# Mixer scheduling rework: deferred value-channel convolutions, one scan pipeline over all chunks, retimed delayed work

A Trainium2 kernel in Tile, reviewed for correctness before it was run.

## The reference

~~~python
import jax, jax.numpy as jnp
from jax import lax
import numpy as np
D_MODEL = 1024
BATCH = 1
SEQ = 1024
DEPTH = 1
D_MIX = D_MODEL
D_CONV = D_MIX // 2
CONV_GROUPS = 8
CONV_GROUP_DIM = D_CONV // CONV_GROUPS
CONV_WIDTH = 3
GDN_HEADS = 4
GDN_HEAD_DIM = (D_MIX - D_CONV) // GDN_HEADS
GDN_WIDTH = GDN_HEADS * GDN_HEAD_DIM
GDN_CONV_WIDTH = 4
GDN_CHUNK = 64
D_FF = 2816
NORM_EPS = 1e-6
D_IN_PROJ = 3 * D_CONV + 4 * GDN_WIDTH + 2 * GDN_HEADS
kernel_name = 'hybrid_conv_gdn_macaron'
def rmsnorm(x, w, eps=NORM_EPS):
    xf = x.astype(jnp.float32)
    y = xf * lax.rsqrt(jnp.mean(xf * xf, axis=-1, keepdims=True) + eps)
    return (y * w.astype(jnp.float32)).astype(x.dtype)
def l2norm(x, eps=NORM_EPS):
    return x * lax.rsqrt(jnp.sum(x * x, axis=-1, keepdims=True) + eps)
def swiglu_ffn(x, w_in, w_out):
    gate, up = jnp.split(x @ w_in, 2, axis=-1)
    return (jax.nn.silu(gate) * up) @ w_out
def causal_depthwise_conv(x, w):
    K, C = w.shape
    return lax.conv_general_dilated(
        x, w[:, None, :].astype(x.dtype), window_strides=(1,), padding=[(K - 1, 0)],
        dimension_numbers=('NWC', 'WIO', 'NWC'), feature_group_count=C)
def short_conv_mixer(b_gate, c_gate, h, conv_w, out_gain):
    y = b_gate * causal_depthwise_conv(c_gate * h, conv_w)
    bsz, t, _ = y.shape
    y = rmsnorm(y.reshape(bsz, t, CONV_GROUPS, CONV_GROUP_DIM),
                out_gain.reshape(CONV_GROUPS, CONV_GROUP_DIM))
    return y.reshape(bsz, t, D_CONV)
def gated_delta_rule_chunked(q, k, v, g, beta):
    bsz, t, nh, dk = q.shape
    dv = v.shape[-1]
    c = GDN_CHUNK
    n = t // c
    q = q * (dk ** -0.5)
    to_chunks = lambda a: a.reshape(bsz, n, c, nh, a.shape[-1]).transpose(0, 3, 1, 2, 4)
    q, k, v = to_chunks(q), to_chunks(k), to_chunks(v)
    beta = beta.reshape(bsz, n, c, nh).transpose(0, 3, 1, 2)
    g = jnp.cumsum(g.reshape(bsz, n, c, nh).transpose(0, 3, 1, 2), axis=-1)
    k_beta = k * beta[..., None]
    v_beta = v * beta[..., None]
    causal = jnp.tril(jnp.ones((c, c), dtype=bool))
    strict = jnp.tril(jnp.ones((c, c), dtype=bool), -1)
    gdiff = g[..., :, None] - g[..., None, :]
    decay = jnp.exp(jnp.where(causal, gdiff, -jnp.inf))
    lower = jnp.where(strict, jnp.einsum('bhncd,bhnsd->bhncs', k_beta, k) * decay, 0.0)
    rhs = jnp.concatenate([v_beta, k_beta * jnp.exp(g)[..., None]], axis=-1)
    sol = lax.linalg.triangular_solve(lower, rhs, left_side=True, lower=True, unit_diagonal=True)
    u, w = sol[..., :dv], sol[..., dv:]
    attn_intra = jnp.where(causal, jnp.einsum('bhncd,bhnsd->bhncs', q, k) * decay, 0.0)
    q_dec = q * jnp.exp(g)[..., None]
    k_dec = k * jnp.exp(g[..., -1:] - g)[..., None]
    g_last = jnp.exp(g[..., -1])
    xs = tuple(jnp.moveaxis(a, 2, 0) for a in (q_dec, k_dec, u, w, attn_intra, g_last))
    def step(state, inp):
        q_c, k_c, u_c, w_c, a_c, gl = inp
        v_new = u_c - jnp.einsum('bhck,bhkv->bhcv', w_c, state)
        o_c = jnp.einsum('bhck,bhkv->bhcv', q_c, state) + jnp.einsum('bhcs,bhsv->bhcv', a_c, v_new)
        state = state * gl[..., None, None] + jnp.einsum('bhck,bhcv->bhkv', k_c, v_new)
        return state, o_c
    s0 = jnp.zeros((bsz, nh, dk, dv), jnp.float32)
    _, o = lax.scan(step, s0, xs)
    return o.transpose(1, 0, 3, 2, 4).reshape(bsz, t, nh, dv)
def gated_deltanet_mixer(q, k, v, z, b, a, conv_w, A_log, dt_bias, norm_w):
    bsz, t, _ = q.shape
    qkv = jax.nn.silu(causal_depthwise_conv(jnp.concatenate([q, k, v], axis=-1), conv_w))
    q, k, v = jnp.split(qkv.astype(jnp.float32), 3, axis=-1)
    heads = lambda a_: a_.reshape(bsz, t, GDN_HEADS, GDN_HEAD_DIM)
    q, k, v = l2norm(heads(q)), l2norm(heads(k)), heads(v)
    beta = jax.nn.sigmoid(b.astype(jnp.float32))
    g = -jnp.exp(A_log.astype(jnp.float32)) * jax.nn.softplus(a.astype(jnp.float32) + dt_bias.astype(jnp.float32))
    o = gated_delta_rule_chunked(q, k, v, g, beta)
    o = rmsnorm(o, norm_w) * jax.nn.silu(heads(z).astype(jnp.float32))
    return o.reshape(bsz, t, GDN_WIDTH).astype(z.dtype)
def setup_inputs(seed: int = 0) -> dict:
    key = jax.random.key(seed)
    ks = jax.random.split(key, 20)
    nrm = lambda k_, shape, fan_in: jax.random.normal(k_, shape, jnp.float32) * (fan_in ** -0.5)
    gain = lambda k_, shape: 1.0 + 0.05 * jax.random.normal(k_, shape, jnp.float32)
    L = DEPTH
    return {
        'x': jax.random.normal(ks[0], (BATCH, SEQ, D_MODEL), jnp.float32),
        'ffn1_norm': gain(ks[1], (L, D_MODEL)),
        'ffn1_w_in': nrm(ks[2], (L, D_MODEL, 2 * D_FF), D_MODEL),
        'ffn1_w_out': nrm(ks[3], (L, D_FF, D_MODEL), D_FF),
        'mix_norm': gain(ks[4], (L, D_MODEL)),
        'w_mix_in': nrm(ks[5], (L, D_MODEL, D_IN_PROJ), D_MODEL),
        'conv_short_w': nrm(ks[6], (L, CONV_WIDTH, D_CONV), CONV_WIDTH),
        'conv_out_norm': gain(ks[7], (L, D_CONV)),
        'gdn_conv_w': nrm(ks[8], (L, GDN_CONV_WIDTH, 3 * GDN_WIDTH), GDN_CONV_WIDTH),
        'gdn_A_log': jnp.log(jax.random.uniform(ks[9], (L, GDN_HEADS), jnp.float32, 1.0, 16.0)),
        'gdn_dt_bias': 1.0 + 0.1 * jax.random.normal(ks[10], (L, GDN_HEADS), jnp.float32),
        'gdn_out_norm': gain(ks[11], (L, GDN_HEAD_DIM)),
        'w_mix_out': nrm(ks[12], (L, D_MIX, D_MODEL), D_MIX),
        'ffn2_norm': gain(ks[13], (L, D_MODEL)),
        'ffn2_w_in': nrm(ks[14], (L, D_MODEL, 2 * D_FF), D_MODEL),
        'ffn2_w_out': nrm(ks[15], (L, D_FF, D_MODEL), D_FF),
        'final_norm': gain(ks[16], (D_MODEL,)),
    }
def reference(x, ffn1_norm, ffn1_w_in, ffn1_w_out, mix_norm, w_mix_in, conv_short_w, conv_out_norm,
              gdn_conv_w, gdn_A_log, gdn_dt_bias, gdn_out_norm, w_mix_out, ffn2_norm, ffn2_w_in,
              ffn2_w_out, final_norm):
    sizes = [D_CONV, D_CONV, D_CONV, GDN_WIDTH, GDN_WIDTH, GDN_WIDTH, GDN_WIDTH, GDN_HEADS, GDN_HEADS]
    splits = np.cumsum(sizes)[:-1].tolist()
    h = x
    for layer in range(DEPTH):
        h = h + 0.5 * swiglu_ffn(rmsnorm(h, ffn1_norm[layer]), ffn1_w_in[layer], ffn1_w_out[layer])
        u = rmsnorm(h, mix_norm[layer]) @ w_mix_in[layer]
        cb, cc, ch, gq, gk, gv, gz, gb, ga = jnp.split(u, splits, axis=-1)
        y_conv = short_conv_mixer(cb, cc, ch, conv_short_w[layer], conv_out_norm[layer])
        y_gdn = gated_deltanet_mixer(gq, gk, gv, gz, gb, ga, gdn_conv_w[layer], gdn_A_log[layer],
                                     gdn_dt_bias[layer], gdn_out_norm[layer])
        h = h + jnp.concatenate([y_conv, y_gdn], axis=-1) @ w_mix_out[layer]
        h = h + 0.5 * swiglu_ffn(rmsnorm(h, ffn2_norm[layer]), ffn2_w_in[layer], ffn2_w_out[layer])
    return rmsnorm(h, final_norm)
_drawn_inputs = setup_inputs
def setup_inputs(seed=0):
    import zlib
    import numpy as np
    out = dict(_drawn_inputs(seed))
    spreads = {}
    factors = {'gdn_A_log': 3.363, 'gdn_dt_bias': 8.0, 'gdn_out_norm': 3.82, 'ffn2_norm': 3.404}
    for name, (base, spread) in spreads.items():
        noise = np.random.default_rng([zlib.crc32(name.encode()), seed]).standard_normal(out[name].shape)
        drawn = base * np.exp(spread * noise) if base else spread * noise
        out[name] = __import__('jax').numpy.asarray(drawn.astype(out[name].dtype))
    for name, factor in factors.items():
        out[name] = (out[name] * factor).astype(out[name].dtype)
    return out
~~~

## The kernel before

This version passed the check below.

Parts that the change does not touch are left out, as marked.

~~~python
from contextlib import ExitStack
import concourse.bass as bass
import concourse.tile as tile
from concourse import mybir
from concourse._compat import with_exitstack
F32 = mybir.dt.float32
F32R = mybir.dt.float32r
AF = mybir.ActivationFunctionType
ALU = mybir.AluOpType
P = 128
D = 1024
T = 1024
KT = D // P
KH = KT // 2
HALF = 512
NH = T // HALF
FF = 2816
NJ = FF // P
NK = NJ // 2
HEADS = 4
C = 128
NCH = T // C
CPH = NCH // NH
EPS = 1e-6
SLOTS = 56
RAWS = 8
WBUFS = 7
TEMPS = 16
AHEAD_PREP, AHEAD_LOAD = 4, 9
BLK = 32
NB = C // BLK
PACE = (3.0, 2.6)
EARLY = 5
C_ID, C_LE, C_GT, C_ONE = 0, 128, 256, 384
C_IND = 512
C_PN = C_IND + 2
C_PP = C_PN + 8
NCONST = C_PP + 8
V_N = {"ffn1": 0, "mix": 8, "ffn2": 16, "final": 24}
V_CS = 32
V_CO = V_CS + 12
V_GC = V_CO + 4
V_AL = V_GC + 48
V_DT = V_AL + 4
V_GN = V_DT + 4
NVEC = V_GN + 1
# ... lines 47 to 65 left out
):
    nc = tc.nc
    PS = bass.MemoryType.PSUM
    const = ctx.enter_context(tc.tile_pool(name="const", bufs=1))
    dram = ctx.enter_context(tc.tile_pool(name="dram", bufs=1, space=bass.MemoryType.DRAM))
    wp = ctx.enter_context(tc.tile_pool(name="wp", bufs=1))
    xp = ctx.enter_context(tc.tile_pool(name="xp", bufs=1))
    def slot(dt, name):
        return xp.tile([P, HALF], dt, name=name, tag="s", bufs=SLOTS)
    def raw_tile(name="raw"):
        return wp.tile([P, HALF], F32, name=name, tag="raw", bufs=RAWS)
    def tt_tile(name):
        return wp.tile([P, HALF], F32, name=name, tag="tt", bufs=4)
    def load(src):
        raw = raw_tile()
        tc.keep_in_program_order(nc.sync.dma_start(out=raw, in_=src))
        return raw
    def split(src, alloc, names=("hi", "lo")):
        hi = alloc(F32R, names[0])
        lo = alloc(F32R, names[1])
# ... lines 86 to 88 left out
    def wsplit(src):
        return split(src, lambda dt, name: wp.tile([P, HALF], dt, name=name, tag=name, bufs=WBUFS), ("whi", "wlo"))
    def pool_tt(out, in0, in1, op):
        tc.keep_in_program_order(nc.gpsimd.tensor_tensor(out=out, in0=in0, in1=in1, op=op))
    tasks, done_to = [], [0, 0, 0]
    def task(run=None, prep=None, load=None):
        tasks.append((load, prep, run))
    def run_tasks(to=None, between=None):
# ... lines 97 to 110 left out
    def psum(tag="ps"):
        bufs = {"ps": 8, "mm": 4, "aux": 4}[tag]
        return scope["ps"].tile([P, 512], F32, name=f"ps_{tag}", tag=tag, bufs=bufs)
    def temp4(dt, name):
        return scope["temp"](dt, name)
    def temp(dt, name):
        return temp4(dt, name)[:, 3:HALF + 3]
    vs = const.tile([P, NVEC], F32, name="vs")
    nc.scalar.dma_start(out=vs, in_=vec)
    cs = const.tile([P, NCONST], F32, name="cs")
    nc.scalar.dma_start(out=cs, in_=cst)
    early = const.tile([P, 1], F32, name="early")
# ... lines 123 to 139 left out
    count, queue = [0], []
    def later(n, f):
        queue.append((count[0] + n, f))
    def tick():
        count[0] += 1
        due = [f for n, f in queue if n <= count[0]]
# ... lines 146 to 157 left out
    class Norm:
        def __init__(self, hh, bank="ps"):
            self.hh, self.acc, self.rb, self.bank, self.waiting = hh, None, None, bank, []
        def square(self, d, eng=None):
            sq = temp(F32, "sq") if self.acc is not None else slot(F32, "nacc")
# ... lines 163 to 167 left out
        def factor(self, total):
            ms = const.tile([P, 4], F32, name="ms", tag="ms", bufs=2)
            nc.vector.tensor_scalar(out=ms, in0=total, scalar1=1.0 / D, scalar2=EPS, op0=ALU.mult, op1=ALU.add)
            self.rs = const.tile([P, 4], F32, name="rs", tag="rs", bufs=4)
            nc.gpsimd.tensor_tensor(out=self.rs, in0=ms, in1=pneg[:, 0:4], op=ALU.pow)
        def reduce(self):
            cp = psum(self.bank)
            for b in range(4):
# ... lines 176 to 179 left out
        def by_tokens(self, src):
            tot = const.tile([P, 8], F32, name="tot", tag="tot", bufs=2)
# ... lines 182 to 184 left out
            both = const.tile([P, 4], F32, name="both", tag="both", bufs=2)
# ... lines 186 to 204 left out
    class Blocks:
# ... lines 206 to 211 left out
        def norm1(self, rb, d):
            hd_ = self.h[0][d]
            nc.vector.scalar_tensor_tensor(out=hd_, in0=hd_, scalar=self.gain(d), in1=rb,
                                           op0=ALU.mult, op1=ALU.mult)
        def split1(self, d):
            self.b["A11" if d < KH else "A12"][d % KH] = split(self.h[0][d], slot)
        def begin2(self, k):
            h2 = self.h[1]
            nc.scalar.activation(out=h2[k], in_=h2[k], func=AF.Copy, scale=self.gain(k))
            nc.vector.scalar_tensor_tensor(out=h2[k], in0=h2[k + KH], scalar=self.gain(k + KH), in1=h2[k],
                                           op0=ALU.mult, op1=ALU.add)
        def sums(self, part, rb):
            h, b = self.h, self.b
            if part == 0:
# ... lines 226 to 246 left out
    class Pair:
        def __init__(self, x, srcs, first, done):
            self.x, self.srcs, self.first, self.done = x, srcs, first, done
            self.r, self.t, self.w = {}, {}, {}
        def get(self, *names):
            for n in names:
                row, col_ = int(n[1]) - 1, int(n[2]) - 1
                self.r[n] = load(self.srcs[col_][:, row * HALF:(row + 1) * HALF])
        def ready(self, n, src=None):
            self.w[n] = wsplit(self.r[n] if src is None else src)
        def tsum(self, n, p, q, op):
# ... lines 258 to 347 left out
    def gate_pair(x, w_in, j, gs, store):
        t = {}
        def first(ps):
            c = temp4(F32, "c11")
            nc.scalar.activation(out=c[:, 3:HALF + 3], in_=ps, func=AF.Silu)
# ... lines 353 to 365 left out
    G_BLOCKS = ("A11", "A12", "A22", "S1", "nS2", "S3", "S4")
    def ffn_in(x, norms, w_in, name, start=None):
        gs = {}
        g_dr = {n: [dram.tile([P, HALF], F32, name=f"{name}{n}{k}") for k in range(NK)] for n in G_BLOCKS}
# ... lines 370 to 400 left out
    def ffn_out(acc, fill, g_dr, w_out, t1_done, t2_done, by_tile=False):
# ... lines 402 to 406 left out
        def step(banks, a, b, k, start, held=None):
# ... lines 408 to 416 left out
            def ready():
# ... lines 418 to 427 left out
                ops["w"] = wsplit(tsum[b, k] if b[0] != "B" else r[b])
            def run():
                if start and k == 0:
                    banks[:] = [psum() for _ in range(KH)]
# ... lines 432 to 472 left out
    def scoped(stack, name, temps=0):
        scope["sb"] = stack.enter_context(tc.tile_pool(name=name, bufs=1))
        scope["ps"] = stack.enter_context(tc.tile_pool(name=name + "ps", bufs=1, space=PS))
        scope["temp"] = lambda dt, n: scope["sb"].tile([P, HALF + 4], dt, name=n, tag="t", bufs=temps)
    def residual(src):
        tiles = [[None] * KT for _ in range(NH)]
        def fill(hf, d):
# ... lines 480 to 483 left out
    h_dr = [[dram.tile([P, HALF], F32, name=f"h_dr{hf}{d}") for d in range(KT)] for hf in range(NH)]
    with ExitStack() as stack:
# ... lines 486 to 498 left out
        def first_heads(pairs):
# ... lines 500 to 508 left out
            for p in four:
                p.x_ps = psum()
                p.ready("B11")
            def first(k):
                x.norm1(norms[0].rb, k)
                x.split1(k)
            def run(k):
                for p in four:
                    w, ks = p.w["B11"], slice(k * P, (k + 1) * P)
# ... lines 518 to 543 left out
        g_dr = ffn_in(x, norms, w1_in, "f1", first_heads)
        acc, fill = residual([[xT[hf, d] for d in range(KT)] for hf in range(NH)])
        xm = Blocks(acc, "mix")
        nm = [Norm(acc[hf]) for hf in range(NH)]
        def t1_done():
            for d in range(KT):
                nm[0].square(d)
                nc.sync.dma_start(out=h_dr[0][d], in_=acc[0][d])
            nm[0].after(14, 4)
            def go():
                for d in range(KT):
                    xm.norm1(nm[0].rb, d)
                    xm.split1(d)
            nm[0].then(go)
        def t2_done(d):
            nm[1].square(d, nc.vector if d < KH else None)
            nc.sync.dma_start(out=h_dr[1][d], in_=acc[1][d])
            if d < KH:
                xm.begin2(d)
        ffn_out(acc, fill, g_dr, w1_out, t1_done, t2_done)
        task(lambda: nm[1].after(8, 4))
        rb2 = const.tile([P, HALF], F32, name="rb2")
        nm[1].then(lambda: nc.scalar.copy(out=rb2, in_=nm[1].rb))
        wba = const.tile([P, 12, 8], F32, name="wba")
        nc.sync.dma_start(out=wba[:, 0:KT, :], in_=w_ba)
        nc.vector.tensor_tensor(out=wba[:, KT:12, :], in0=wba[:, KH:KT, :], in1=wba[:, 0:KH, :], op=ALU.subtract)
        wba2 = const.tile([P, 12, 16], F32R, name="wba2")
        nc.scalar.copy(out=wba2[:, :, 0:8], in_=wba)
        nc.vector.tensor_tensor(out=wba2[:, :, 8:16], in0=wba, in1=wba2[:, :, 0:8].bitcast(F32), op=ALU.subtract)
        ba = const.tile([P, NCH, 8], F32, name="ba")
        def project_ba(hf):
            pb = psum()
            parts = ([(0, "A11"), (KH, "A12")], [(0, "S1"), (KT, "A22")])[hf]
            steps = [(w0 + k, xm.b[n][k][i]) for w0, n in parts for k in range(KH) for i in range(2)]
            for n, (k, v) in enumerate(steps):
                nc.tensor.matmul(out=pb[0:16, :], lhsT=wba2[:, k, :], rhs=v, start=(n == 0), stop=(n == len(steps) - 1))
            bas = temp(F32, "bas")
            nc.scalar.copy(out=bas[0:16], in_=pb[0:16, :])
            later(10, lambda: finish_ba(hf, bas))
        def finish_ba(hf, bas):
            pt = psum()
            for c in range(CPH):
                nc.tensor.transpose(out=pt[:, c * 16:(c + 1) * 16], in_=bas[0:16, c * C:(c + 1) * C],
                                    identity=ident[0:16, 0:16])
            ptv = pt[:, 0:16 * CPH].rearrange("p (c e) -> p c e", e=16)
            bl = const.tile([P, CPH, 8], F32, name="bl", tag="bl", bufs=1)
            nc.vector.tensor_copy(out=bl, in_=ptv[:, :, 8:16])
            bah = ba[:, hf * CPH:(hf + 1) * CPH, :]
            nc.vector.tensor_tensor(out=bah, in0=ptv[:, :, 0:8], in1=bl, op=ALU.add)
            if hf == 1:
                gates()
        def small(name, n=NCH * HEADS):
            return const.tile([P, n], F32, name=name, tag=name)
# ... lines 597 to 600 left out
        def gates():
# ... lines 602 to 605 left out
            nc.vector.tensor_tensor(out=ch(ya), in0=ba[:, :, 4:8],
                                    in1=vs[:, V_DT:V_DT + 4].unsqueeze(1).broadcast_to([P, NCH, HEADS]), op=ALU.add)
            ny = small("ny")
            nc.vector.tensor_scalar(out=ny, in0=ya, scalar1=-1.0, scalar2=None, op0=ALU.mult)
# ... lines 610 to 619 left out
            poly = small("poly")
            nc.vector.tensor_scalar(out=poly, in0=s2, scalar1=1.0 / 15, scalar2=1.0 / 13, op0=ALU.mult, op1=ALU.add)
            for n in (11, 9, 7, 5, 3, 1):
                nc.vector.tensor_tensor(out=poly, in0=poly, in1=s2, op=ALU.mult)
                nc.vector.tensor_scalar(out=poly, in0=poly, scalar1=1.0 / n, scalar2=None, op0=ALU.add)
            nc.vector.tensor_tensor(out=poly, in0=poly, in1=ut, op=ALU.mult)
            nc.vector.tensor_scalar(out=ya, in0=ya, scalar1=0.0, scalar2=None, op0=ALU.max)
            nc.vector.scalar_tensor_tensor(out=gcol, in0=poly, scalar=2.0, in1=ya, op0=ALU.mult, op1=ALU.add)
            nc.vector.tensor_scalar(out=gcol, in0=gcol, scalar1=-1.0, scalar2=None, op0=ALU.mult)
            nc.vector.tensor_tensor(out=ch(gcol), in0=ch(gcol),
                                    in1=ealog.unsqueeze(1).broadcast_to([P, NCH, HEADS]), op=ALU.mult)
        qkv_dr = [[dram.tile([P, HEADS, HALF], F32, name=f"qkv_dr{g}{hf}") for hf in range(NH)] for g in range(3)]
        u_dr = [dram.tile([P, HALF + 3], F32, name=f"u_dr{n}") for n in range(12)]
        def conv4(n, hf, u, acc):
            wc = V_GC + 4 * n
            nc.scalar.activation(out=acc, in_=u[:, 3:HALF + 3], func=AF.Copy, scale=vcol(wc + 3))
            for i in range(3):
                nc.vector.scalar_tensor_tensor(out=acc, in0=u[:, i:i + HALF], scalar=vcol(wc + i), in1=acc,
                                               op0=ALU.mult, op1=ALU.add)
            nc.scalar.activation(out=acc, in_=acc, func=AF.Silu)
            nc.sync.dma_start(out=qkv_dr[n // HEADS][hf][:, n % HEADS, :], in_=acc)
        def qkv_pair(n):
            us = {}
            def first(ps):
                u = temp4(F32, "u")
                nc.scalar.copy(out=u[:, 3:HALF + 3], in_=ps)
                return u
            def done(name, tile_):
                us[name] = tile_
                i = int(name[2]) - 1
                t1, t2 = (us.get(f"C{hf}{i + 1}") for hf in (1, 2))
                if t1 is not None and t2 is not None:
                    nc.scalar.copy(out=t2[:, 0:3], in_=t1[:, HALF:HALF + 3])
                    nc.sync.dma_start(out=u_dr[n + i], in_=t2[:, 0:HALF + 3])
                    nc.gpsimd.memset(t1[:, 0:3], 0.0)
                    conv4(n + i, 0, t1, temp(F32, "cv"))
            return Pair(xm, (w_qkv[n], w_qkv[n + 1]), first, done)
        pairs = [qkv_pair(n) for n in (4, 6, 0, 2, 8, 10)]
        early_heads(pairs[:EARLY])
        all_pairs(pairs, xm, nm[1], {0: lambda: project_ba(0), 2: lambda: project_ba(1)})
        order = [w_z[t] for t in range(HEADS)] + [w_cv[i * 4 + t] for t in range(4) for i in (1, 2, 0)]
        loaded, ahead = [], []
        def load_unit():
            if order:
                src = order.pop(0)
                loaded.append([load(src[:, i * HALF:(i + 1) * HALF]) for i in range(2)])
        def get_unit():
            if loaded:
                ahead.append([wsplit(r) for r in loaded.pop(0)])
        n_qkv = len(tasks)
        task(None, get_unit, load_unit)
        task(None, None, load_unit)
        run_tasks(n_qkv)
    z_dr = [dram.tile([P, HEADS, HALF], F32, name=f"z_dr{hf}") for hf in range(NH)]
    y_dr = [[[dram.tile([P, 2, HALF], F32, name=f"y_dr{part}{hf}{pr}") for pr in range(2)]
             for hf in range(NH)] for part in range(2)]
    with ExitStack() as stack:
        scoped(stack, "mx")
        mx = scope["sb"]
        def halo(dt, name):
            return mx.tile([P, HALF + 4], dt, name=name, tag="halo", bufs=3)
        scope["temp"] = halo
        a21 = []
        for k in range(KH):
            r = tt_tile("h21")
            nc.sync.dma_start(out=r, in_=h_dr[1][k])
            nc.vector.scalar_tensor_tensor(out=r, in0=r, scalar=xm.gain(k), in1=rb2, op0=ALU.mult, op1=ALU.mult)
            a21.append(split(r, slot))
# ... lines 688 to 695 left out
        def gt_tile(name, bufs=None):
            if name not in ring:
                return mx.tile([P, HEADS * P], F32, name=name, tag=name, bufs=bufs)
            used[name] = used.get(name, -1) + 1
            return ring[name][used[name] % len(ring[name])]
        def col(name, n=HEADS):
            return mx.tile([P, n], F32, name=name, tag=name, bufs=2)
        def per_head(ps, lhs, rhs, start=True, stop=True):
            for t in range(HEADS):
                sl = slice(t * P, (t + 1) * P)
                nc.tensor.matmul(out=ps[:, sl], lhsT=lhs[:, sl], rhs=rhs[:, sl], start=start, stop=stop)
        def flip(src):
            ps = psum("aux")
            for t in range(HEADS):
                sl = slice(t * P, (t + 1) * P)
                nc.tensor.transpose(out=ps[:, sl], in_=src[:, sl], identity=ident)
            return ps
        def cols(a, c):
            return a[:, c * HEADS:(c + 1) * HEADS]
        ghi = mx.tile([P, NCH * HEADS], F32R, name="ghi")
        nc.vector.tensor_copy(out=ghi, in_=gcol)
        glo = mx.tile([P, NCH * HEADS], F32R, name="glo")
        nc.vector.tensor_tensor(out=glo, in0=gcol, in1=ghi.bitcast(F32), op=ALU.subtract)
        mask = mx.tile([P, 2 * P], F32R, name="mask")
# ... lines 720 to 722 left out
        for i in range(2):
            yf = mx.tile([P, HEADS * P], F32, name=f"yf{i}")
            nc.gpsimd.memset(yf, 0.0)
            yfull.append(yf)
            xs = mx.tile([64, HEADS * 64], F32, name=f"x64{i}")
# ... lines 728 to 731 left out
        def small_tile(name, bufs=2):
            return mx.tile([P, HEADS * BLK], F32, name=name, tag=name, bufs=bufs)
        def rows(r, n=BLK):
            return slice(r * BLK, r * BLK + n)
        def blocks(ps, pairs, lhs, rhs):
            for src, dst in pairs:
                for t in range(HEADS):
                    nc.tensor.matmul(out=ps[rows(dst), t * BLK:(t + 1) * BLK], lhsT=lhs(t, src, dst),
                                     rhs=rhs(t, src), start=True, stop=True,
                                     tile_position=(src * BLK, dst * BLK))
        def compact(a):
            return lambda t, r, *_: a[rows(r), t * BLK:(t + 1) * BLK]
        chunk = {}
        per_chunk = {n: small(n) for n in ("bk2", "gl", "qn", "qn2")}
        stash = [{n: dram.tile([P, HEADS * P], F32, name=f"st_{n}{c}") for n in ("kg", "qg", "v", "kd", "at", "lt")}
                 for c in range(NCH)]
        diag_l = [dram.tile([CPH, HEADS, P, BLK], F32, name=f"diag_l{g}") for g in range(NH)]
        diag_x = [dram.tile([CPH, HEADS, P, BLK], F32, name=f"diag_x{g}") for g in range(NH)]
        def keep(c, name, tile_):
            nc.sync.dma_start(out=stash[c][name], in_=tile_)
        def build(c):
            hf, ts = c // CPH, slice((c % CPH) * C, (c % CPH + 1) * C)
            qT, kT, vT = gt_tile("qT"), gt_tile("kT"), gt_tile("vT")
            for g, dst in ((1, kT), (0, qT), (2, vT)):
                nc.sync.dma_start(out=heads(dst), in_=qkv_dr[g][hf][:, :, ts])
            r0 = []
            for part in (ghi, glo):
                r = gt_tile("r0")
                nc.gpsimd.tensor_tensor(out=heads(r), in0=over_heads(le), in1=along(cols(part, c).bitcast(F32)),
                                        op=ALU.mult)
                r0.append(r)
            yield
            ssq = col("ssq", 2 * HEADS)
            pk2 = flip(kT)
            for t in range(HEADS):
                junk = mx.tile([P, P], F32, name="junk", tag="junk", bufs=1)
                nc.scalar.activation(out=junk, in_=pk2[:, t * P:(t + 1) * P], func=AF.Square,
                                     accum_out=ssq[:, t:t + 1])
            bk2 = cols(per_chunk["bk2"], c)
            nc.vector.tensor_scalar(out=bk2, in0=ssq[:, 0:HEADS], scalar1=EPS, scalar2=None, op0=ALU.add)
            nc.vector.reciprocal(out=bk2, in_=bk2)
            nc.vector.tensor_tensor(out=bk2, in0=bk2, in1=cols(beta, c), op=ALU.mult)
            pd = psum("aux")
            for i, r in enumerate(r0):
# ... lines 776 to 797 left out
            for r in range(NB):
                nc.scalar.copy(out=hd(dl)[rows(r)], in_=heads(lt)[rows(r), :, rows(r)])
            nc.sync.dma_start(out=diag_l[hf][c % CPH].rearrange("h p j -> p h j"), in_=hd(dl))
            yield
            pq = psum("aux")
# ... lines 803 to 810 left out
            for t in range(HEADS):
                junk = mx.tile([P, P], F32, name="junk", tag="junk", bufs=1)
# ... lines 813 to 831 left out
        def solve(g):
            nb = CPH * HEADS * NB
            hr = BLK // 2
            lb, xb = [tt_tile(f"lb{i}")[0:nb] for i in range(2)], [tt_tile(f"xb{i}")[0:nb] for i in range(2)]
            for i in range(2):
                half = slice(i * HALF, (i + 1) * HALF)
                nc.sync.dma_start(out=lb[i], in_=diag_l[g].rearrange("c h (r i) j -> (c h r) (i j)", i=BLK)[:, half])
                nc.sync.dma_start(out=xb[i], in_=eye[:, half])
            yield
            for j in range(BLK - 1):
                lrow, xrow = ((t[j // hr][:, j % hr * BLK:(j % hr + 1) * BLK]) for t in (lb, xb))
                for i in range(2):
# ... lines 844 to 847 left out
                    tmp = mx.tile([nb, hr * hr], F32, name="sv", tag="sv", bufs=1)
# ... lines 849 to 859 left out
        def finish(c):
# ... lines 861 to 897 left out
            p64 = mx.tile([P, HEADS * 64], F32, name="p64", tag="p64", bufs=1)
# ... lines 899 to 911 left out
        def scan(c):
            hf, ts = c // CPH, slice((c % CPH) * C, (c % CPH + 1) * C)
            kg, qg, v, kd, at, y, gl, bk2, qn, qn2 = chunk.pop(c)
            state = carry[0]
            if state is not None:
                pr = psum("aux")
                per_head(pr, kg, state)
# ... lines 919 to 924 left out
            yield
            if c < NCH - 1:
                pu = psum("aux")
                per_head(pu, kd, vn)
                new = gt_tile("state", 2)
                if state is None:
                    nc.scalar.copy(out=new, in_=pu)
                else:
                    for t in range(HEADS):
                        sl = slice(t * P, (t + 1) * P)
# ... lines 935 to 939 left out
            for t in range(HEADS):
                sl = slice(t * P, (t + 1) * P)
                if state is not None:
                    nc.tensor.matmul(out=po[:, sl], lhsT=qg[:, sl], rhs=state[:, sl], start=True, stop=False)
                nc.tensor.matmul(out=po[:, sl], lhsT=at[:, sl], rhs=vn[:, sl], start=(state is None), stop=True)
            zt = gt_tile("zt", 1)
            while not z_done:
                next(rest)
            nc.sync.dma_start(out=heads(zt), in_=z_dr[hf][:, :, ts])
            ot = gt_tile("ot", 1)
            oss = col("oss")
            for t in range(HEADS):
                junk = mx.tile([P, P], F32, name="junk", tag="junk", bufs=1)
# ... lines 953 to 967 left out
            for pr_ in range(2):
                nc.sync.dma_start(out=y_dr[1][hf][pr_][:, :, ts], in_=heads(yt)[:, 2 * pr_:2 * pr_ + 2, :])
            yield
        def conv_norm(acc, t, hf):
            sq = mx.tile([P, HALF], F32, name="sq", tag="cs", bufs=3)
            nc.scalar.activation(out=sq, in_=acc, func=AF.Square)
            def reduce():
                pc2 = psum("mm")
                for b in range(4):
                    nc.tensor.matmul(out=pc2[:, 2 * b:2 * b + 2], lhsT=sq[:, b * P:(b + 1) * P], rhs=ind2,
                                     start=True, stop=True)
                ms = mx.tile([P, 8], F32, name="cms", tag="cms", bufs=2)
                nc.vector.tensor_scalar(out=ms, in0=pc2[:, 0:8], scalar1=1.0 / 64, scalar2=EPS,
                                        op0=ALU.mult, op1=ALU.add)
                rs = mx.tile([P, 8], F32, name="crs", tag="crs", bufs=2)
                nc.gpsimd.tensor_tensor(out=rs, in0=ms, in1=pneg[:, 0:8], op=ALU.pow)
                later(6, lambda: scale(rs))
            def scale(rs):
                rw = mx.tile([P, HALF], F32, name="rw", tag="cs", bufs=3)
                nc.scalar.copy(out=rw.rearrange("p (e i) -> p e i", i=64), in_=along(rs, 64))
                rb = psum("mm")
                for b in range(4):
                    nc.tensor.matmul(out=rb[:, b * P:(b + 1) * P], lhsT=rw[:, b * P:(b + 1) * P],
                                     rhs=ident, start=True, stop=True)
                nc.vector.scalar_tensor_tensor(out=acc, in0=acc, scalar=vcol(V_CO + t), in1=rb,
                                               op0=ALU.mult, op1=ALU.mult)
                nc.sync.dma_start(out=y_dr[0][hf][t // 2][:, t % 2, :], in_=acc)
            later(4, reduce)
        z_done = []
        def unit_steps(evac):
            w = ahead.pop(0)
            load_unit()
            get_unit()
            for hf in range(NH):
                ps = psum("mm")
                for k in range(KT):
                    wk, ks = w[k // KH], slice(k % KH * P, (k % KH + 1) * P)
                    mm3(ps, wk[0][:, ks], wk[1][:, ks], *xs_all[hf][k], k == 0, k == KT - 1)
                    if k < KT - 1:
                        yield
                evac(hf, ps)
                yield
        def z_steps():
            for t in range(HEADS):
                def evac(hf, ps):
                    s = mx.tile([P, HALF], F32, name="s", tag="cs", bufs=3)
                    nc.scalar.activation(out=s, in_=ps, func=AF.Silu)
                    nc.sync.dma_start(out=z_dr[hf][:, t, :], in_=s)
                yield from unit_steps(evac)
            z_done.append(True)
        def conv_steps():
            for t in range(4):
                ccs, us, accs = [], [], []
                def evac_c(hf, ps):
                    cc = mx.tile([P, HALF], F32, name="cc", tag="cs", bufs=3)
                    nc.scalar.copy(out=cc, in_=ps)
                    ccs.append(cc)
                def evac_h(hf, ps):
                    u = halo(F32, "u")
                    if hf == 0:
                        nc.vector.memset(u[:, 0:2], 0.0)
                    else:
                        nc.vector.tensor_copy(out=u[:, 0:2], in_=us[0][:, HALF:HALF + 2])
                    nc.vector.tensor_tensor(out=u[:, 2:HALF + 2], in0=ps, in1=ccs[hf], op=ALU.mult)
                    us.append(u)
                    wc = V_CS + 3 * t
                    acc = mx.tile([P, HALF], F32, name="acc", tag="acc", bufs=3)
                    nc.scalar.activation(out=acc, in_=u[:, 2:HALF + 2], func=AF.Copy, scale=vcol(wc + 2))
                    for i in range(2):
                        nc.vector.scalar_tensor_tensor(out=acc, in0=u[:, i:i + HALF], scalar=vcol(wc + i), in1=acc,
                                                       op0=ALU.mult, op1=ALU.add)
                    accs.append(acc)
                def evac_b(hf, ps):
                    nc.vector.tensor_tensor(out=accs[hf], in0=ps, in1=accs[hf], op=ALU.mult)
                    conv_norm(accs[hf], t, hf)
                for evac in (evac_c, evac_h, evac_b):
                    yield from unit_steps(evac)
        def others():
            yield from z_steps()
            yield from conv_steps()
        def late_convs():
            for n in (4, 5, 6, 7, 0, 1, 2, 3, 8, 9, 10, 11):
                u = halo(F32, "u")
                nc.sync.dma_start(out=u[:, 0:HALF + 3], in_=u_dr[n])
                yield
                conv4(n, 1, u, mx.tile([P, HALF], F32, name="cv", tag="acc", bufs=3))
                yield
        late = late_convs()
        rest = others()
        owed = [0.0]
        def pump(n):
            owed[0] += n
            while owed[0] >= 1:
                owed[0] -= 1
                next(rest, None)
        def pipeline(gens, lag):
            gens, live = list(gens), []
            while gens or live:
                if gens and (not live or live[-1][1] >= lag):
                    live.append([gens.pop(0), 0])
                for e in list(live):
                    if next(e[0], live) is live:
                        live.remove(e)
                    else:
                        e[1] += 1
                        yield
        def inverse_and_scan(c):
            yield from finish(c)
            yield from scan(c)
        def drive(main, n_main, side, n_side):
            for _ in main:
                pump(n_main)
                for _ in range(n_side):
                    next(side, None)
        def second_half():
            for _ in pipeline([build(c) for c in (6, 7)], 6):
                pump(PACE[1])
                yield
            solving = solve(1)
            for _ in solving:
                next(solving, None)
                yield
        rings(qT=3, kT=3, vT=3, v=2, dec=3, kd=2, lt=2, eb=2)
        drive(pipeline([build(c) for c in range(CPH)], 3), PACE[0], late, 1)
        for _ in late:
            pass
        side = solve(0)
        drive(pipeline([build(c) for c in (4, 5)], 3), PACE[0], side, 3)
        for _ in side:
            pass
        rings(qT=2, kT=1, vT=1, v=1, dec=1, kd=1, lt=1, eb=1, kg=2, qg=2, vs=2, kds=2, at=2, lts=1, zt=1, ot=1)
        side = second_half()
        drive(pipeline([inverse_and_scan(c) for c in range(CPH)], 5), PACE[1], side, 1)
        for _ in side:
            pass
        for _ in rest:
            pass
        h2 = [[None] * KT for _ in range(NH)]
        h2_dr = [[dram.tile([P, HALF], F32, name=f"h2_dr{hf}{d}") for d in range(KT)] for hf in range(NH)]
        x2 = Blocks(h2, "ffn2")
        norms2 = [Norm(h2[0], "mm"), Norm(h2[1])]
        def mix_out(part, hf, bank="mm"):
            ys, w = [], {}
            def loads(u):
                if u == 0:
                    ys[:] = [load(y_dr[part][hf][k // 2][:, k % 2, :]) for k in range(4)]
                w[u] = [load(w_mo[part, u][:, i * HALF:(i + 1) * HALF]) for i in range(2)]
            def ready(u):
                if u == 0:
                    ys[:] = [split(y, slot) for y in ys]
                w[u] = [wsplit(r) for r in w[u]]
                if part == 0:
                    for d in (2 * u, 2 * u + 1):
                        h2[hf][d] = slot(F32, "h2")
                        tc.keep_in_program_order(nc.scalar.dma_start(out=h2[hf][d], in_=h_dr[hf][d]))
            def run(u, dd):
                d = 2 * u + dd
                ps = psum(bank)
                for k in range(4):
                    wk, sl = w[u][k // 2], slice((k % 2 * 2 + dd) * P, (k % 2 * 2 + dd + 1) * P)
                    mm3(ps, wk[0][:, sl], wk[1][:, sl], *ys[k], k == 0, k == 3)
                hn = h2[hf][d]
                nc.vector.tensor_tensor(out=hn, in0=ps, in1=hn, op=ALU.add)
                if part == 1:
                    norms2[hf].square(d, nc.vector if hf else None)
                    nc.sync.dma_start(out=h2_dr[hf][d], in_=hn)
                    if hf == 1 and d >= KH:
                        x2.begin2(d - KH)
            for u in range(4):
                task(lambda u=u: run(u, 0), lambda u=u: ready(u), lambda u=u: loads(u))
                task(lambda u=u: run(u, 1))
        run_tasks()
        scans = pipeline([inverse_and_scan(c) for c in range(CPH, NCH)], 5)
        for n in range(4):
            tick()
            next(scans)
        mix_out(0, 0)
        mix_out(1, 0)
        task(lambda: norms2[0].after(8, 4))
        norms2[0].then(lambda: [x2.norm1(norms2[0].rb, d) for d in range(KT)])
        mix_out(0, 1)
        left = [len(tasks)]
        def between():
            for _ in range(2):
                next(scans, None)
        run_tasks(len(tasks), between)
        for _ in scans:
            pass
        while queue:
            tick()
        task(None, lambda: [x2.split1(d) for d in range(KT)])
        mix_out(1, 1)
        n_mix = len(tasks)
        task(lambda: norms2[1].after(8, 4))
        g_dr = ffn_in(x2, norms2, w2_in, "f2")
        run_tasks(n_mix)
    with ExitStack() as stack:
        scoped(stack, "f2", TEMPS)
        acc, fill = residual(h2_dr)
        last = [Norm(acc[hf]) for hf in range(NH)]
        def pre_scaled(d):
            return d % 3 == 1
        def gain(hf, d):
            a = acc[hf][d]
            nc.scalar.activation(out=a, in_=a, func=AF.Copy, scale=vcol(V_N["final"] + d))
        def scale_out(hf, cut=slice(0, HALF)):
            rb = temp(F32, "rbs")
            nc.scalar.copy(out=rb[:, cut], in_=last[hf].rb[:, cut])
            for d in range(KT):
                a = acc[hf][d][:, cut]
                if pre_scaled(d):
                    nc.gpsimd.tensor_tensor(out=a, in0=a, in1=rb[:, cut], op=ALU.mult)
                else:
                    nc.vector.scalar_tensor_tensor(out=a, in0=a, scalar=vcol(V_N["final"] + d),
                                                   in1=last[hf].rb[:, cut], op0=ALU.mult, op1=ALU.mult)
                (nc.scalar if hf and pre_scaled(d) else nc.sync).dma_start(out=out[hf, d][:, cut], in_=a)
        def out_t1():
            for d in range(KT):
                last[0].square(d)
            last[0].after(14, 4)
            last[0].then(lambda: [gain(0, d) for d in range(KT) if pre_scaled(d)] and scale_out(0))
        def out_t2(d):
            last[1].square(d, nc.vector)
# ... lines 1191 to 1196 left out
        ms, rs = (const.tile([P, 4], F32, name=n) for n in ("last_ms", "last_rs"))
# ... lines 1198 to 1205 left out
        for i in range(2):
# ... lines 1207 to 1209 left out
            scale_out(1, slice(2 * i * P, (2 * i + 2) * P))
        while queue:
            tick()
def _constants(np):
    a = np.arange(P)
# ... lines 1215 to 1219 left out
def kernel(**inputs):
# ... lines 1221 to 1227 left out
    def w_in(w):
        w = w.reshape(KT, P, 2, NJ, P).transpose(3, 2, 1, 0, 4)
        return w.reshape(NJ, 2, P, KT * P)
    def col_tiles(w):
        n = w.shape[1] // P
        return w.reshape(KT, P, n, P).transpose(2, 1, 0, 3).reshape(n, P, KT * P)
    wm = a["w_mix_in"][0]
    vec = [chan(a["ffn1_norm"][0]), chan(a["mix_norm"][0]), chan(a["ffn2_norm"][0]), chan(a["final_norm"]),
# ... lines 1236 to 1241 left out
    arrays = {
        "xT": a["x"][0].T.reshape(KT, P, NH, HALF).transpose(2, 0, 1, 3),
        "xtok": a["x"][0].reshape(NH, KH, P, 2, HALF),
        "w1_in": w_in(a["ffn1_w_in"][0]),
# ... lines 1246 to 1259 left out
    args = [nc.dram_tensor(k, v.shape, mybir.dt.from_np(v.dtype), kind="ExternalInput").ap()
            for k, v in arrays.items()]
    out = nc.dram_tensor("out_0_dram", (NH, KT, P, HALF), F32, kind="ExternalOutput").ap()
# ... lines 1263 to 1268 left out
~~~

## The change

The change takes load off the end of the projection phase. The first-half convolutions of the four value tiles are parked raw in `v_dr` and done later by `late_convs`, beside the chunk builds. The two scan pipelines become one over all eight chunks, so chunk 4 can start while chunk 3 drains, and `inverse_and_scan` finishes the second-half builds and solve before chunk 4 needs them. Delayed work is retimed: an extra step lies between a build's loads and their first use, the group-norm reduction waits longer, `pump` keeps the tick count moving once the projections run out, and the splits before the second FFN are spread over the last mix tasks.

~~~diff
--- before.py
+++ after.py
@@ -628,8 +628,9 @@
             nc.vector.tensor_scalar(out=gcol, in0=gcol, scalar1=-1.0, scalar2=None, op0=ALU.mult)
             nc.vector.tensor_tensor(out=ch(gcol), in0=ch(gcol),
                                     in1=ealog.unsqueeze(1).broadcast_to([P, NCH, HEADS]), op=ALU.mult)
         qkv_dr = [[dram.tile([P, HEADS, HALF], F32, name=f"qkv_dr{g}{hf}") for hf in range(NH)] for g in range(3)]
+        v_dr = [dram.tile([P, HALF + 3], F32, name=f"v_dr{n}") for n in range(HEADS)]
         u_dr = [dram.tile([P, HALF + 3], F32, name=f"u_dr{n}") for n in range(12)]
         def conv4(n, hf, u, acc):
             wc = V_GC + 4 * n
             nc.scalar.activation(out=acc, in_=u[:, 3:HALF + 3], func=AF.Copy, scale=vcol(wc + 3))
@@ -651,9 +652,12 @@
                 if t1 is not None and t2 is not None:
                     nc.scalar.copy(out=t2[:, 0:3], in_=t1[:, HALF:HALF + 3])
                     nc.sync.dma_start(out=u_dr[n + i], in_=t2[:, 0:HALF + 3])
                     nc.gpsimd.memset(t1[:, 0:3], 0.0)
-                    conv4(n + i, 0, t1, temp(F32, "cv"))
+                    if n < 2 * HEADS:
+                        conv4(n + i, 0, t1, temp(F32, "cv"))
+                    else:
+                        nc.sync.dma_start(out=v_dr[n + i - 2 * HEADS], in_=t1[:, 0:HALF + 3])
             return Pair(xm, (w_qkv[n], w_qkv[n + 1]), first, done)
         pairs = [qkv_pair(n) for n in (4, 6, 0, 2, 8, 10)]
         early_heads(pairs[:EARLY])
         all_pairs(pairs, xm, nm[1], {0: lambda: project_ba(0), 2: lambda: project_ba(1)})
@@ -760,8 +764,9 @@
                 nc.gpsimd.tensor_tensor(out=heads(r), in0=over_heads(le), in1=along(cols(part, c).bitcast(F32)),
                                         op=ALU.mult)
                 r0.append(r)
             yield
+            yield
             ssq = col("ssq", 2 * HEADS)
             pk2 = flip(kT)
             for t in range(HEADS):
                 junk = mx.tile([P, P], F32, name="junk", tag="junk", bufs=1)
@@ -991,9 +996,9 @@
                                      rhs=ident, start=True, stop=True)
                 nc.vector.scalar_tensor_tensor(out=acc, in0=acc, scalar=vcol(V_CO + t), in1=rb,
                                                op0=ALU.mult, op1=ALU.mult)
                 nc.sync.dma_start(out=y_dr[0][hf][t // 2][:, t % 2, :], in_=acc)
-            later(4, reduce)
+            later(7, reduce)
         z_done = []
         def unit_steps(evac):
             w = ahead.pop(0)
             load_unit()
@@ -1045,22 +1050,24 @@
         def others():
             yield from z_steps()
             yield from conv_steps()
         def late_convs():
-            for n in (4, 5, 6, 7, 0, 1, 2, 3, 8, 9, 10, 11):
+            first = [(n, 0, v_dr[n - 8]) for n in (8, 9, 10, 11)]
+            for n, hf, src in first + [(n, 1, u_dr[n]) for n in (4, 5, 6, 7, 0, 1, 2, 3, 8, 9, 10, 11)]:
                 u = halo(F32, "u")
-                nc.sync.dma_start(out=u[:, 0:HALF + 3], in_=u_dr[n])
+                nc.sync.dma_start(out=u[:, 0:HALF + 3], in_=src)
                 yield
-                conv4(n, 1, u, mx.tile([P, HALF], F32, name="cv", tag="acc", bufs=3))
+                conv4(n, hf, u, mx.tile([P, HALF], F32, name="cv", tag="acc", bufs=3))
                 yield
         late = late_convs()
         rest = others()
         owed = [0.0]
         def pump(n):
             owed[0] += n
             while owed[0] >= 1:
                 owed[0] -= 1
-                next(rest, None)
+                if next(rest, rest) is rest:
+                    tick()
         def pipeline(gens, lag):
             gens, live = list(gens), []
             while gens or live:
                 if gens and (not live or live[-1][1] >= lag):
@@ -1070,11 +1077,16 @@
                         live.remove(e)
                     else:
                         e[1] += 1
                         yield
+        scanned = set()
         def inverse_and_scan(c):
+            if c == CPH:
+                for _ in side:
+                    pass
             yield from finish(c)
             yield from scan(c)
+            scanned.add(c)
         def drive(main, n_main, side, n_side):
             for _ in main:
                 pump(n_main)
                 for _ in range(n_side):
@@ -1096,18 +1108,23 @@
         for _ in side:
             pass
         rings(qT=2, kT=1, vT=1, v=1, dec=1, kd=1, lt=1, eb=1, kg=2, qg=2, vs=2, kds=2, at=2, lts=1, zt=1, ot=1)
         side = second_half()
-        drive(pipeline([inverse_and_scan(c) for c in range(CPH)], 5), PACE[1], side, 1)
-        for _ in side:
-            pass
+        scans = pipeline([inverse_and_scan(c) for c in range(NCH)], 5)
+        while CPH - 1 not in scanned:
+            next(scans)
+            pump(PACE[1])
+            next(side, None)
+        LEFT=[0]
         for _ in rest:
-            pass
+            LEFT[0] += 1
+        print('LEFT',LEFT)
         h2 = [[None] * KT for _ in range(NH)]
         h2_dr = [[dram.tile([P, HALF], F32, name=f"h2_dr{hf}{d}") for d in range(KT)] for hf in range(NH)]
         x2 = Blocks(h2, "ffn2")
         norms2 = [Norm(h2[0], "mm"), Norm(h2[1])]
-        def mix_out(part, hf, bank="mm"):
+        def mix_out(part, hf, also=None):
+            bank = "mm"
             ys, w = [], {}
             def loads(u):
                 if u == 0:
                     ys[:] = [load(y_dr[part][hf][k // 2][:, k % 2, :]) for k in range(4)]
@@ -1134,30 +1151,27 @@
                     if hf == 1 and d >= KH:
                         x2.begin2(d - KH)
             for u in range(4):
                 task(lambda u=u: run(u, 0), lambda u=u: ready(u), lambda u=u: loads(u))
-                task(lambda u=u: run(u, 1))
+                task(lambda u=u: run(u, 1), also and (lambda u=u: also(u)))
         run_tasks()
-        scans = pipeline([inverse_and_scan(c) for c in range(CPH, NCH)], 5)
-        for n in range(4):
+        for n in range(6):
             tick()
             next(scans)
         mix_out(0, 0)
         mix_out(1, 0)
         task(lambda: norms2[0].after(8, 4))
         norms2[0].then(lambda: [x2.norm1(norms2[0].rb, d) for d in range(KT)])
         mix_out(0, 1)
-        left = [len(tasks)]
         def between():
             for _ in range(2):
                 next(scans, None)
         run_tasks(len(tasks), between)
         for _ in scans:
             pass
         while queue:
             tick()
-        task(None, lambda: [x2.split1(d) for d in range(KT)])
-        mix_out(1, 1)
+        mix_out(1, 1, lambda u: [x2.split1(d) for d in (2 * u, 2 * u + 1)])
         n_mix = len(tasks)
         task(lambda: norms2[1].after(8, 4))
         g_dr = ffn_in(x2, norms2, w2_in, "f2")
         run_tasks(n_mix)
~~~

## The check

The check is the build for the chip, then a run in the instruction-level simulator with its race detector on. The run must end, and the outputs must be finite and agree with the reference within bounds. The ways it can end:

A. it passes
B. a data race: two accesses to the same memory (SBUF, PSUM or DRAM) that nothing orders, a PSUM bank conflict among them
C. a semaphore race: a wait that different increments can meet, or an increment or clear that is not ordered with a wait and can change what the wait sees
D. deadlock or hang: instructions wait on each other for ever, whether the build finds the cycle, the simulator stops, or the run times out
E. NaN or inf turns up in an output or on the way
F. wrong values: finite, but they differ from the reference by more than the check allows
G. a read of memory that was never written or still holds another tile's data, or an access out of bounds
H. the build refuses the kernel: no space, an operand or instruction that the hardware rules do not allow, or a check of the builder such as low-precision accumulation
I. the chip stops the program with an error

## The review, before the run

**Least trusted place: `qkv_dr[2][0]`, the first-half convolved values.**

Previously `done` called `conv4(n + i, 0, t1, ...)` for every pair, so all of `qkv_dr[g][0]` was written in the projection phase. Now `if n < 2 * HEADS` excludes the pairs starting at 8 and 10. Tiles 8 to 11 only go raw to `v_dr`. The sole remaining writer of `qkv_dr[2][0]` is `conv4(n, hf, u, ...)` inside `late_convs`, with `hf` 0.

The reader is `build(c)` for c = 0..3. Its first segment, before any `yield`, runs `for g, dst in ((1, kT), (0, qT), (2, vT))` and loads `qkv_dr[g][hf][:, :, ts]`. The driver is unchanged: `drive(pipeline([build(c) for c in range(CPH)], 3), PACE[0], late, 1)`. `drive` takes a main step first, then one step of `late`.

Tracing the steps in program order:
- Main step 1 is `build(0)` segment 1, which loads vT for all four heads. `late` has not been advanced; none of the four heads is written.
- Late step 1 only loads `u` from `v_dr[0]`. Late step 2 writes head 0. Heads 1, 2 and 3 follow at late steps 4, 6 and 8.
- `build(1)` starts in the round where `build(0)` takes its fourth segment. Four late steps have run by then, so heads 2 and 3 are still unwritten.
- `build(2)` starts about six late steps after that, when all four heads are present.

Tile derives dependencies from the order of the code. A load that precedes its writer gets no read-after-write edge; the later store is merely ordered behind the load. The added `yield` does not help, because it comes after the loads. No line advances `late` before the drive. Chunks 0 and 1 therefore read a DRAM tile that was never written. If nothing refuses the read itself, the NaN fill reaches v, the scan state and the output.

**Other places checked**
- `v_dr` itself: stored in `done` from `t1[:, 0:HALF + 3]` after the halo memset and read later in `late_convs`. Shape, order and the index `n - 8` are right.
- Second-half convolutions: `for _ in late: pass` completes them before builds 4 and 5 are traced. Safe.
- `side` inside `inverse_and_scan`: `scans` drains it only while `side` is suspended, so there is no generator re-entry. Builds 6 and 7 and `solve(1)` are traced before `finish(4)`. Safe.
- `y_dr[1][0]`: the loop runs until chunk 3 is in `scanned`, which is added after that scan's stores. Safe.
- `y_dr[0][0]`, tile 3: taking one tick per `mm3`, its reduction comes 7 ticks after evacuation and its scaling 6 later, 13 in all. The second half gives 8 ticks and `range(6)` gives 6, so 14 cover it. The second half's scaling lands a few tasks into mixing, before `mix_out(0, 1)` loads it.
- Tag "cs", 3 buffers: `sq` now lives 7 ticks and evacuations are 8 apart, so demand stays within three.
- `next(rest, rest) is rest`: the steps yield None, so only exhaustion triggers the tick.
- `split1` as a prep in `mix_out(1, 1)`: the queue was drained first, so `norm1` has been traced, and preps run before the FFN uses the splits.
- Rings: the extra `yield` moves a build's uses of kT and vT one segment later relative to the next build's loads. With `kT=1, vT=1` and lag 6 this is a smaller doubt, because parts of `build` are not visible. It could only give wrong values later.
- "halo" and "acc", 3 buffers: late convolutions may meet `conv_steps`, but the late tiles are short-lived. Low deadlock risk.

The unwritten value tile is certain from the visible lines. What is uncertain is whether the failure is named as the unwritten read or as the NaN it brings.

Chances: A 0.03, B 0.02, C 0.01, D 0.05, E 0.24, F 0.04, G 0.55, H 0.05, I 0.01.

Forecast: G

## The result

The version produced NaN or inf.

~~~text
NonfiniteError: qkv_dr20_294 has 65536 nan elements, 100%
~~~

## The repair

A later version passed the same check. Against the failing version:

~~~diff
--- before.py
+++ after.py
@@ -750,19 +750,19 @@
         stash = [{n: dram.tile([P, HEADS * P], F32, name=f"st_{n}{c}") for n in ("kg", "qg", "v", "kd", "at", "lt")}
                  for c in range(NCH)]
         diag_l = [dram.tile([CPH, HEADS, P, BLK], F32, name=f"diag_l{g}") for g in range(NH)]
         diag_x = [dram.tile([CPH, HEADS, P, BLK], F32, name=f"diag_x{g}") for g in range(NH)]
         def keep(c, name, tile_):
             nc.sync.dma_start(out=stash[c][name], in_=tile_)
         def build(c):
             hf, ts = c // CPH, slice((c % CPH) * C, (c % CPH + 1) * C)
             qT, kT, vT = gt_tile("qT"), gt_tile("kT"), gt_tile("vT")
-            for g, dst in ((1, kT), (0, qT), (2, vT)):
+            for g, dst in ((1, kT), (0, qT)):
                 nc.sync.dma_start(out=heads(dst), in_=qkv_dr[g][hf][:, :, ts])
             r0 = []
             for part in (ghi, glo):
                 r = gt_tile("r0")
                 nc.gpsimd.tensor_tensor(out=heads(r), in0=over_heads(le), in1=along(cols(part, c).bitcast(F32)),
                                         op=ALU.mult)
                 r0.append(r)
             yield
             yield
@@ -806,18 +806,19 @@
             yield
             pq = psum("aux")
             per_head(pq, kT, qT)
             at = dec
             nc.vector.tensor_tensor(out=at, in0=pq, in1=dec, op=ALU.mult)
             nc.gpsimd.affine_select(out=heads(at), in_=heads(at), pattern=[[0, HEADS], [1, C]], base=0,
                                     channel_multiplier=-1, compare_op=ALU.is_ge, fill=0.0)
             keep(c, "at", at)
             yield
+            nc.sync.dma_start(out=heads(vT), in_=qkv_dr[2][hf][:, :, ts])
             pq2 = flip(qT)
             for t in range(HEADS):
                 junk = mx.tile([P, P], F32, name="junk", tag="junk", bufs=1)
                 nc.scalar.activation(out=junk, in_=pq2[:, t * P:(t + 1) * P], func=AF.Square,
                                      accum_out=ssq[:, HEADS + t:HEADS + t + 1])
             nc.vector.tensor_scalar(out=ssq, in0=ssq, scalar1=EPS, scalar2=None, op0=ALU.add)
             nrm = col("nrm", 2 * HEADS)
             nc.gpsimd.tensor_tensor(out=nrm, in0=ssq, in1=ppn, op=ALU.pow)
             nc.gpsimd.tensor_tensor(out=kT, in0=kT, in1=eb, op=ALU.mult)
@@ -1094,19 +1095,24 @@
         def second_half():
             for _ in pipeline([build(c) for c in (6, 7)], 6):
                 pump(PACE[1])
                 yield
             solving = solve(1)
             for _ in solving:
                 next(solving, None)
                 yield
         rings(qT=3, kT=3, vT=3, v=2, dec=3, kd=2, lt=2, eb=2)
-        drive(pipeline([build(c) for c in range(CPH)], 3), PACE[0], late, 1)
+        builds = pipeline([build(c) for c in range(CPH)], 3)
+        for _ in range(6):
+            next(builds)
+            pump(PACE[0])
+            next(late), next(late)
+        drive(builds, PACE[0], late, 1)
         for _ in late:
             pass
         side = solve(0)
         drive(pipeline([build(c) for c in (4, 5)], 3), PACE[0], side, 3)
         for _ in side:
             pass
         rings(qT=2, kT=1, vT=1, v=1, dec=1, kd=1, lt=1, eb=1, kg=2, qg=2, vs=2, kds=2, at=2, lts=1, zt=1, ot=1)
         side = second_half()
         scans = pipeline([inverse_and_scan(c) for c in range(NCH)], 5)
~~~

## Which parts matter

Each of these was run through the same check:

- only the part of the repair at lines 759 to 759 (from `for g, dst in ((1, kT), (0, qT), (2, vT)):`) of the failing version: gave wrong values ("output 0 (1, 1024, 1024): relative error 1.086e+00 (under 2e-2 is asked for); farthest at (0, 159, 607): 2.557358741760254 for -3.16868257522583")
- only the part of the repair at lines 815 to 815 (from `pq2 = flip(qT)`) of the failing version: produced NaN or inf, as before
- only the part of the repair at lines 1103 to 1103 (from `drive(pipeline([build(c) for c in range(CPH)], 3), PACE[0], late, 1)`) of the failing version: produced NaN or inf, as before
- the repair without its part at lines 759 to 759 (from `for g, dst in ((1, kT), (0, qT), (2, vT)):`) of the failing version: produced NaN or inf, as before
- the repair without its part at lines 815 to 815 (from `pq2 = flip(qT)`) of the failing version: gave wrong values ("output 0 (1, 1024, 1024): relative error 1.086e+00 (under 2e-2 is asked for); farthest at (0, 159, 607): 2.557358741760254 for -3.16868257522583")
- the repair without its part at lines 1103 to 1103 (from `drive(pipeline([build(c) for c in range(CPH)], 3), PACE[0], late, 1)`) of the failing version: produced NaN or inf, as before

## Why

**Fault.** The change takes the convolved first-half values out of the projection phase. In `done`, `if n < 2 * HEADS:` leaves `conv4` to the query and key pairs. The first halves of the value tiles only go raw to `v_dr`. After that, the only writer of `qkv_dr[2][0]` is `conv4(n, hf, u, ...)` in `late_convs`, with `hf` 0. The reader stayed where it was: the first segment of `build(c)` loads it through `for g, dst in ((1, kT), (0, qT), (2, vT)):`.

**Order.** `drive(pipeline([build(c) for c in range(CPH)], 3), PACE[0], late, 1)` takes a main step, then one step of `late`.
- Main step 1 is the first segment of `build(0)`. No step of `late` has run, so none of the four heads has been written.
- Heads 0, 1, 2 and 3 are written at late steps 2, 4, 6 and 8.
- `build(1)` does its loads at main step 5, after four late steps, with heads 0 and 1 written and 2 and 3 not.

A load that stands before its writer in the code gets no edge from that writer. The later store is ordered behind the load. The new second `yield` comes after the loads and cannot help.

**Message.** `qkv_dr20` is g = 2, hf = 0. One load is P × HEADS × C = 128 × 4 × 128 = 65536 elements. "65536 nan elements, 100%" therefore means that none of the four heads was there. That fits `build(0)`; the load of `build(1)` would be half written.

**Repair.** It has three parts, and the runs show that all three are needed.
- Line 759 drops the value load from the first segment. Without this part the NaN stays, because the early load is still there.
- Line 815 puts the load after the `yield` that follows `keep(c, "at", at)`. Without it the values are wrong, with the same error, 1.086e+00, as line 759 alone. In both runs no printed line loads `vT`; removing the load only silences the NaN.
- Line 1103 runs six main steps with two late steps each. Without it NaN remains.

The counts agree. In `build`, the moved load is in the fifth segment if the omitted lines hold no `yield`, and in the sixth if they hold one.
- With one late step per main step, the fifth segment of `build(0)` is main step 6, after five late steps: heads 2 and 3 are missing. The sixth is main step 8, after seven: head 3 is missing.
- With the new loop, ten late steps precede main step 6 and thirteen precede main step 8. Eight are enough.

Lines 759 and 815 move the reader back and line 1103 moves the writers forward, so every writer precedes its reader in the code. This is a cure.

The passing version's diff leaves alone `later(7, reduce)`, the new `pump`, the single `scans` pipeline, the spread `split1` and the `print`. They have nothing to do with this failure.

A smaller repair would leave `build` alone and put eight `next(late)` calls before the drive. It is not run, and it would give up some overlap.

**Not settled.** The number of hidden yields in `build` is not shown. Nor is why an unloaded `vT` gave finite values: the definition of `rings` is left out.

## On a chip

Yes: the load would stand ahead of the store on a chip too, so chunk 0, and half the heads of chunk 1, would use whatever those DRAM bytes held, most likely giving wrong output with perhaps no error. This rests on the code order; nothing shown says what unwritten DRAM holds on a chip.

## The review in hindsight

The review named the cause but chose another letter: G at 0.55, with E at 0.24. The fault, the tile and the step order are all as the run shows. The deciding step was to list the writers of `qkv_dr[2][0]` after the change, then to count `drive`: "Main step 1 is `build(0)` segment 1, which loads vT for all four heads. `late` has not been advanced".

The slip is in the ending: "If nothing refuses the read itself, the NaN fill reaches v, the scan state and the output." It left open whether the unwritten read would be refused and weighted that the higher. `qkv_dr` tiles are F32 tiles from the `dram` pool, each with its own name, and no head of `qkv_dr[2][0]` had been written when `build(0)` loaded it. What the load met was the fill, and the check reported it as NaN at the load itself, before v or the output.

Its remark that the added `yield` "does not help, because it comes after the loads" also holds. The repair moved the load itself; that `yield` now stands before the load and counts among the segments that delay it.

## What to carry to other kernels

When a write is moved into a generator that is interleaved with its readers, list every reader of that buffer and count, in code order, how many steps of the writer have run at each first read. Builder-derived dependencies order a read only behind writes that precede it in the code. Moving the read later may not be enough: here the load moved alone still met unwritten heads, and the repair also stepped the writer twice as fast at the start. A variant that makes the NaN vanish by dropping the load has not cured anything; compare the values.
